# A change to a kernel

A Trainium2 kernel in raw Bass for eight cores. Each change is traced through the code before it is run; then its result is given, and at the end why.

## The inputs

From the reference program:

~~~python
D_MODEL = 2048
BATCH = 4
SEQ = 4096
DEPTH = 1
D_MIX = D_MODEL
D_GLA = D_MIX // 2
D_SWA = D_MIX - D_GLA
GLA_HEADS = 4
GLA_DK = D_GLA // 2 // GLA_HEADS
GLA_DV = D_GLA // GLA_HEADS
GLA_KW = GLA_HEADS * GLA_DK
GATE_RANK = 16
GATE_TAU = 16.0
GLA_CHUNK = 64
SWA_HEAD_DIM = 64
SWA_Q_HEADS = D_SWA // SWA_HEAD_DIM
SWA_KV_HEADS = 2
SWA_GROUP = SWA_Q_HEADS // SWA_KV_HEADS
SWA_KVW = SWA_KV_HEADS * SWA_HEAD_DIM
WINDOW = 128
D_FF = 4 * D_MODEL
SPLITS = (GLA_KW, GLA_KW, D_GLA, D_GLA, GATE_RANK, D_SWA, SWA_KVW, SWA_KVW)
D_IN = sum(SPLITS)
ALPHA = (2 * DEPTH) ** 0.25
BETA = (8 * DEPTH) ** -0.25
LN_EPS = 1e-5
RMS_EPS = 1e-5
kernel_name = "hybrid_gla_swa_sink_deepnorm"
def setup_inputs(seed: int = 0) -> dict:
    key = jax.random.key(seed)
    ks = jax.random.split(key, 12)
    f32 = jnp.float32
    x = jax.random.normal(ks[0], (BATCH, SEQ, D_MODEL), f32)
    col_scale = np.concatenate([np.full((s,), BETA if i in (2, 6, 7) else 1.0, np.float32)
                                for i, s in enumerate(SPLITS)])
    w_in = jax.random.normal(ks[1], (DEPTH, D_MODEL, D_IN), f32) * (D_MODEL ** -0.5) * jnp.asarray(col_scale)
    w_gk2 = jax.random.normal(ks[2], (DEPTH, GATE_RANK, GLA_KW), f32) * (GATE_RANK ** -0.5)
    b_gk = 0.1 * jax.random.normal(ks[3], (DEPTH, GLA_KW), f32)
    gla_norm_w = 1.0 + 0.02 * jax.random.normal(ks[4], (DEPTH, GLA_DV), f32)
    swa_sinks = 0.5 * jax.random.normal(ks[5], (DEPTH, SWA_Q_HEADS), f32)
    w_out = jax.random.normal(ks[6], (DEPTH, D_MIX, D_MODEL), f32) * (D_MIX ** -0.5) * BETA
    ln1_g = 1.0 + 0.02 * jax.random.normal(ks[7], (DEPTH, D_MODEL), f32)
    ln1_b = 0.02 * jax.random.normal(ks[8], (DEPTH, D_MODEL), f32)
    w_up = jax.random.normal(ks[9], (DEPTH, D_MODEL, D_FF), f32) * (D_MODEL ** -0.5)
    w_down = jax.random.normal(ks[10], (DEPTH, D_FF, D_MODEL), f32) * (D_FF ** -0.5) * BETA
    k2 = jax.random.split(ks[11], 2)
    ln2_g = 1.0 + 0.02 * jax.random.normal(k2[0], (DEPTH, D_MODEL), f32)
    ln2_b = 0.02 * jax.random.normal(k2[1], (DEPTH, D_MODEL), f32)
    return {"x": x, "w_in": w_in, "w_gk2": w_gk2, "b_gk": b_gk, "gla_norm_w": gla_norm_w,
            "swa_sinks": swa_sinks, "w_out": w_out, "ln1_g": ln1_g, "ln1_b": ln1_b,
            "w_up": w_up, "w_down": w_down, "ln2_g": ln2_g, "ln2_b": ln2_b}
~~~

## The kernel

This version passes the check below. Parts that the changes do not touch are left out, as marked.

~~~python
import contextlib
import numpy as np
import concourse.bass as bass
import concourse.mybir as mybir
from concourse.bass_utils import run_bass_kernel_spmd
F32 = mybir.dt.float32
BF16 = mybir.dt.bfloat16
AF = mybir.ActivationFunctionType
ALU = mybir.AluOpType
D = 2048
NTOK = 2048
NT = 1024
# ... lines 13 to 15 left out
RMS_EPS = 1e-5
# ... lines 17 to 27 left out
class Prog:
# ... lines 29 to 69 left out
    def add(self, eng, fn, reads=(), writes=(), stream=None):
# ... lines 71 to 105 left out
        for key, (val, d) in best.items():
# ... lines 107 to 109 left out
            waits.append(d)
# ... lines 111 to 121 left out
    def emit(self, block, sems_eng, sems_stream):
# ... lines 123 to 128 left out
        def run(h, e):
            for op in self.ops[e]:
                for d in op.waits:
                    sem = sems_stream[d.stream] if d.stream is not None else sems_eng[d.eng]
# ... lines 133 to 152 left out
def drive(main, *lights):
    debt = [0.0 for _ in lights]
    while advance(main):
        for i, (g, rate) in enumerate(lights):
            debt[i] += rate
            while debt[i] >= 1.0:
                debt[i] -= 1.0
                if not advance(g):
                    debt[i] = -1e9
def build_program():
# ... lines 163 to 166 left out
    xT_own = din("xT_own", [16, 128, 2048])
    xT_prev = din("xT_prev", [16, 128, 2048])
    w_kv = din("w_kv", [128, 4608])
    w_qs = din("w_qs", [4, 128, 4096])
    w_gla = din("w_gla", [12, 128, 4096])
# ... lines 172 to 184 left out
    with es:
# ... lines 186 to 188 left out
        XR = [sb(f"xreg{i}", [128, 16384], BF16) for i in range(2)]
        RA = sb("racc", [128, 32768], BF16)
        EX = sb("rext", [128, 8192], BF16)
        EY = sb("rexu", [128, 4096], BF16)
        ident_b = sb("ident_b", [128, 128], BF16)
        ones_b = sb("ones_b", [128, 64], BF16)
        masks_b = sb("masks_b", [128, 4, 128], BF16)
        pat_f = sb("pat_f", [128, 512], F32)
        wgk2_b = sb("wgk2_b", [128, 512], BF16)
        negb = sb("negb", [128, 4], F32)
        normw_bc = sb("normw_bc", [128, 256], F32)
        sinkexp = sb("sinkexp", [128, 8], F32)
        ksT = sb("ksT", [128, 2, 1152], BF16)
        vs = sb("vs", [128, 9, 128], BF16)
        tmpr_t = sb("tmpr", [128, 2, 512], F32)
        S_f = sb("S_f", [128, 4, 256], F32)
        S_b = sb("S_b", [128, 4, 256], BF16)
        negcC = sb("negcC", [128, 4, 8], F32)
        eC = sb("eC", [128, 4, 8], F32)
# ... lines 208 to 212 left out
        def f32v(reg, off, n):
            return reg[:, off:off + 2 * n].bitcast(F32)
        c_f = f32v(RA, 0, 4096).rearrange("p (h t) -> p h t", h=4)
        tmpf = [f32v(RA, 8192 + i * 1024, 512) for i in range(4)]
        qsT = [RA[:, 12288 + i * 4096: 12288 + (i + 1) * 4096].rearrange("p (c t) -> p c t", c=4) for i in range(2)]
        ktT = [RA[:, 20480 + i * 1024: 20480 + (i + 1) * 1024] for i in range(2)]
        qtT = [RA[:, 22528 + i * 1024: 22528 + (i + 1) * 1024] for i in range(2)]
        kd_tok = [RA[:, 24576 + i * 1024: 24576 + (i + 1) * 1024].rearrange("p (t d) -> p t d", d=128) for i in range(2)]
        v_tok = [r.rearrange("p (t e) -> p t e", e=256) for r in (RA[:, 26624:28672], EY[:, 2048:4096])]
        gw = f32v(RA, 28672, 2048).rearrange("p (t e) -> p t e", e=256)
        PT = [EX[:, i * 512:(i + 1) * 512] for i in range(8)]
        swtmp = [f32v(EX, 4096 + i * 1024, 512) for i in range(2)]
        kdT = [EX[:, 6144 + i * 512: 6144 + (i + 1) * 512] for i in range(2)]
        At4 = [EX[:, 7168 + i * 512: 7168 + (i + 1) * 512] for i in range(2)]
        gla_h = [EY[:, 1024 + i * 256:1280 + i * 256] for i in range(4)]
        gkloT = EY[:, 0:1024]
        vsT_h = [tmpr_t[:, i, 0:256].bitcast(BF16) for i in range(2)]
# ... lines 230 to 235 stand in the diff
        acc = [f32v(RA, t * 4096, 2048) for t in range(8)]
        def record(P, wplan):
            T = P.t
            wlog = []
            bank_ctr = [0]
            def next_bank():
                i = bank_ctr[0] % 8
                bank_ctr[0] += 1
                return ps[i]
            small_ctr = [0]
            def next_small(n=1):
                if n > 1 and small_ctr[0] % n:
                    small_ctr[0] += n - small_ctr[0] % n
                i = small_ctr[0] % 64
                small_ctr[0] += n
                return small[:, i:i + n]
            def mm(out, lhsT, rhs, start, stop):
                P.add("pe", lambda h: h.matmul(out, lhsT=lhsT, rhs=rhs, start=start, stop=stop), [lhsT, rhs], [out])
            def tr(out, in_):
                P.add("pe", lambda h: h.transpose(out, in_, ident_b[:]), [in_, ident_b[:]], [out])
            def act(out, in_, func, bias=None, scale=None, accum_out=None):
                kw = {}
                rd = [in_]
                wr = [out]
                if bias is not None:
                    kw["bias"] = bias
                    if not isinstance(bias, float):
                        rd.append(bias)
                if scale is not None:
                    kw["scale"] = scale
                    if not isinstance(scale, float):
                        rd.append(scale)
                if accum_out is not None:
                    kw["accum_out"] = accum_out
                    wr.append(accum_out)
                P.add("act", lambda h: h.activation(out, in_, func, **kw), rd, wr)
            def tt(out, in0, in1, op):
                P.add("dve", lambda h: h.tensor_tensor(out, in0, in1, op), [in0, in1], [out])
            def ts(out, in0, s1, s2, op0, op1):
                rd = [in0] + [s for s in (s1, s2) if s is not None and not isinstance(s, float)]
                P.add("dve", lambda h: h.tensor_scalar(out, in0, s1, s2, op0, op1), rd, [out])
            def stt(out, in0, scalar, in1, op0, op1):
                rd = [in0, in1] + ([] if isinstance(scalar, float) else [scalar])
                P.add("dve", lambda h: h.scalar_tensor_tensor(out, in0, scalar, in1, op0, op1), rd, [out])
            def cp(eng, out, in_):
                if eng == "act":
                    P.add("act", lambda h: h.copy(out, in_), [in_], [out])
                else:
                    P.add(eng, lambda h: h.tensor_copy(out, in_), [in_], [out])
            def memset(out, v):
                P.add("dve", lambda h: h.memset(out, v), [], [out])
            def dma(q, stream, out, in_, reads, writes):
                P.add(q, lambda h: h.dma_start(out=out, in_=in_), reads, writes, stream=stream)
# ... lines 289 to 291 left out
            def alloc_w(j):
                while len(walloc) <= j:
                    _, nk, ncols = wplan[len(walloc)]
# ... lines 295 to 298 left out
                    walloc.append((lo, lo + n))
# ... lines 300 to 308 left out
                    src_ap, nk, ncols = wplan[j]
                    out = w_view(lo, nk, ncols)
                    dma("pool", f"w{j % 6}", out, src_ap.rearrange("p (k n) -> p k n", n=ncols), [], [out])
                    wissued[0] += 1
            def load_w(src_ap, nk, ncols):
                i = len(wlog)
                wlog.append((src_ap, nk, ncols))
                if wplan is None:
                    return i, w_view(0, nk, ncols)
                issue_w()
                assert wissued[0] > i
                return i, w_view(alloc_w(i)[0], nk, ncols)
            def release_w(i):
                if wplan is not None:
# ... lines 323 to 330 stand in the diff
                        xq.append((f"x{half * 4 + kg}", out, piece))
            def issue_x(n):
# ... lines 333 to 353 stand in the diff
                first_own = p == 2
                tok0 = pi * NT
                xT = XV[p % 2]
                mixT = XV[(p + 1) % 2]
                def proj_fm(wv, c0, m, half, bk):
                    for kc in range(16):
                        mm(bk[0:m, :], wv[:, kc, c0:c0 + m], xT[:, kc, half * 512:(half + 1) * 512], kc == 0, kc == 15)
                def proj_tm(wv, c0, n, t, out_ap):
                    for kc in range(16):
                        mm(out_ap, xT[:, kc, t * 128:(t + 1) * 128], wv[:, kc, c0:c0 + n], kc == 0, kc == 15)
# ... lines 364 to 426 stand in the diff
                        bkb = next_bank()[:, :].bitcast(BF16)
# ... lines 428 to 445 stand in the diff
                            act(tf[:, j * 128:(j + 1) * 128], c_f[:, h, cj * 128:(cj + 1) * 128], AF.Exp,
                                bias=negcC[:, h, cj:cj + 1], scale=1.0 / 16.0)
                        tt(kdT[half], bk[:, :], tf, ALU.mult)
                    def v_step(tq):
                        bk = next_bank()
                        for j in range(2):
                            proj_tm(wv, 0, 256, tq * 2 + j, bk[:, j * 256:(j + 1) * 256])
                        cp("dve" if tq % 2 else "act", v_tok[hb][:, tq * 2:tq * 2 + 2, :], bk[:, :].rearrange("p (t e) -> p t e", t=2))
                    k_step(0)
                    yield
# ... lines 456 to 485 stand in the diff
                        for j in range(2):
                            proj_tm(wg, 0, 256, tq * 2 + j, bk[:, j * 256:(j + 1) * 256])
                        tf = tmpf[2 + tq % 2]
                        act(tf, bk[:, :], AF.Exp, scale=-1.0)
                        act(tf, tf, AF.Ln, bias=1.0)
                        act(tf, tf, AF.Exp, scale=-1.0)
                        tt(tf, tf, bk[:, :], ALU.mult)
                        tt(gw[:, tq * 2:tq * 2 + 2, :], tf.rearrange("p (t e) -> p t e", t=2),
                           normw_bc[:].unsqueeze(1).to_broadcast([128, 2, 256]), ALU.mult)
                        if tq == 3:
                            release_w(gi)
                        yield
                def gla_chunks(h):
# ... lines 499 to 546 stand in the diff
                        for c in range(4):
                            bk = next_bank()
                            proj_fm(wq2[c // 2][1], (c % 2) * 128, 128, half, bk)
                            cp("dve" if c % 2 else "act", qsT[g][:, c, half * 512:(half + 1) * 512], bk[:, :])
                            if half == 1 and c % 2:
                                release_w(wq2[c // 2][0])
                            yield
                def swa_blocks(g):
                    def st1(b):
                        for pq in range(2):
                            for kb in range(2):
                                bk = next_bank()
                                kcol = (b + kb) * 128
                                mm(bk[:, :], ksT[pq * 64:(pq + 1) * 64, g, kcol:kcol + 128],
                                   qsT[g][pq * 64:(pq + 1) * 64, :, b * 128:(b + 1) * 128], True, True)
                                mi = 1 if kb == 1 else (3 if (first_own and b == 0) else 2)
                                pt = PT[(b % 2) * 4 + pq * 2 + kb]
                                act(pt, bk[:, :], AF.Exp, scale=0.125)
                                ptv = pt.rearrange("p (c t) -> p c t", c=4)
                                tt(ptv, ptv, masks_b[:, mi, :].unsqueeze(1).to_broadcast([128, 4, 128]), ALU.mult)
                    def st2(b):
                        bn_ = next_bank()
                        bd_ = next_bank()
                        for pq in range(2):
                            for kb in range(2):
                                mm(bn_[pq * 64:(pq + 1) * 64, :], vs[:, b + kb, g * 64:(g + 1) * 64],
                                   PT[(b % 2) * 4 + pq * 2 + kb], kb == 0, kb == 1)
                        for pq in range(2):
                            for kb in range(2):
                                mm(bd_[pq * 64:(pq + 1) * 64, :], ones_b[:, :], PT[(b % 2) * 4 + pq * 2 + kb], kb == 0, kb == 1)
                        sw = swtmp[b % 2]
                        tt(sw.rearrange("p (c t) -> p c t", c=4), bd_[:, :].rearrange("p (c t) -> p c t", c=4),
                           sinkexp[:, g * 4:(g + 1) * 4].unsqueeze(2).to_broadcast([128, 4, 128]), ALU.add)
                        act(sw, sw, AF.Ln)
                        act(sw, sw, AF.Exp, scale=-1.0)
                        tt(mixT[:, 8 + 4 * g: 12 + 4 * g, b * 128:(b + 1) * 128],
                           bn_[:, :].rearrange("p (c t) -> p c t", c=4), sw.rearrange("p (c t) -> p c t", c=4), ALU.mult)
                    st1(0)
                    yield
                    for b in range(8):
                        if b + 1 < 8:
                            st1(b + 1)
                            yield
                        st2(b)
                        yield
                def carry():
                    for g in range(2):
# ... lines 594 to 615 stand in the diff
                old = chain(*late)
                late.clear()
                drive(misc(), (old, 1.0))
                drive(old)
                def load_res(t):
                    dma("sp", f"z{t}", acc[t], x_own[tok0 + t * 128: tok0 + (t + 1) * 128, :], [], [acc[t]])
                drive(swa_proj(0))
                b0, b1 = swa_blocks(0), swa_blocks(1)
                g0, g1, g2, g3 = [gla_chunks(h) for h in range(4)]
                drive(gla_proj(0), (b0, 0.75))
                drive(gla_proj(1), (b0, 0.4), (g0, 1.0))
                drive(g0)
                drive(gla_proj(2), (b0, 0.3), (g1, 1.0))
                drive(g1)
                drive(b0)
                drive(gla_proj(3), (g2, 1.0))
                drive(g2)
# ... lines 633 to 643 left out
                drive(qs1)
                drive(g3)
                wo = {}
                wov = {}
                for q in range(4):
                    for kh in range(2):
                        if q < 2:
                            wo[q, kh], wov[q, kh] = load_w(w_out[q * 2 + kh], 8, 512)
                        else:
                            lo = (q - 2) * 8192 + kh * 4096
                            out = XR[p % 2][:, lo:lo + 4096].rearrange("p (k n) -> p k n", n=512)
                            dma("pool", f"wo{q * 2 + kh}", out, w_out[q * 2 + kh].rearrange("p (k n) -> p k n", n=512), [], [out])
                            wov[q, kh] = out
                def op_unit(q, t):
                    bk = next_bank()
                    for kc in range(16):
                        mm(bk[:, :], mixT[:, kc, t * 128:(t + 1) * 128], wov[q, kc // 8][:, kc % 8, :], kc == 0, kc == 15)
                    zq = acc[t][:, q * 512:(q + 1) * 512]
                    stt(zq, zq, ALPHA, bk[:, :], ALU.mult, ALU.add)
                    P.add("dve", lambda hh, o=bnst[:, t, q, :], i=zq: hh.bn_stats(o, i), [zq], [bnst[:, t, q, :]])
                def stats(t):
                    mv = next_small(2)
                    st = bnst[:, t].rearrange("p a b -> p (a b)")
                    P.add("dve", lambda hh, o=mv, i=st: hh.bn_aggr(o, i), [st], [mv])
                    ln_ = next_small()
                    act(ln_, mv[:, 1:2], AF.Ln, bias=LN_EPS)
                    rs = next_small()
                    act(rs, ln_, AF.Exp, scale=-0.5)
                    return mv[:, 0:1], rs
                def centre(t, mu):
                    stt(acc[t], acc[t], mu, gbc, ALU.subtract, ALU.mult)
                def rescale(t, rs):
                    stt(acc[t], acc[t], rs, bbc, ALU.mult, ALU.add)
# ... lines 677 to 679 left out
                def to_x1T(t):
                    xb = x1b[t % 2]
                    for g8 in range(2):
                        bkb = next_bank()[:, :].bitcast(BF16)
                        for j in range(8):
                            dc = g8 * 8 + j
                            tr(bkb[:, j * 128:(j + 1) * 128], xb[:, dc * 128:(dc + 1) * 128])
                        cp("act", mixT[:, g8 * 8:(g8 + 1) * 8, t * 128:(t + 1) * 128],
                           bkb.rearrange("p (k t) -> p k t", k=8))
                def ln1(t):
                    mu, rs = stats(t)
                    centre(t, mu)
                    rescale(t, rs)
                    act(x1b[t % 2], acc[t], AF.Copy)
                    yield
                    yield
                    to_x1T(t)
                    yield
                def ln2(t):
                    mu, rs = stats(t)
# ... lines 700 to 713 left out
                for q in range(4):
                    for t in range(4):
# ... lines 716 to 726 left out
                        if q == 3:
                            lns.append(ln1(t))
                for q in range(2):
# ... lines 730 to 732 left out
                    release_w(wo[q, 0])
                    release_w(wo[q, 1])
                for t in range(4, 8):
# ... lines 736 to 738 left out
                    lns.append(ln1(t))
                hdn = XV[p % 2]
                def up_unit(wv, fcl, fc, half):
                    bk = next_bank()
                    for kc in range(16):
                        mm(bk[:, :], wv[:, kc, fcl * 128:(fcl + 1) * 128], mixT[:, kc, half * 512:(half + 1) * 512], kc == 0, kc == 15)
                    tf = tmpr[half]
                    act(tf, bk[:, :], AF.Relu)
                    tt(hdn[:, fc, half * 512:(half + 1) * 512], tf, tf, ALU.mult)
                def up_w(s, u):
                    return load_w(w_up[s * 8 + u], 16, 256)
                for s in range(4):
                    u0 = 0
                    if s == 0:
                        u0 = 3
                        first = [up_w(0, u) for u in range(u0)]
                        for half in range(2):
                            for u in range(u0):
# ... lines 757 to 761 left out
                                if half == 1:
                                    release_w(first[u][0])
                    for u in range(u0, 8):
                        wi, wv = up_w(s, u)
# ... lines 766 to 768 left out
                        release_w(wi)
                    if s == 0:
                        load_affine(1)
                    if s == 3 and pi == 0:
                        queue_xT(xT_own, 1, (p + 1) % 2)
                    def down_unit(q, t, wd):
                        bk = next_bank()
                        for fc in range(16):
                            mm(bk[:, :], hdn[:, fc, t * 128:(t + 1) * 128], wd[fc // 8][1][:, fc % 8, :], fc == 0, fc == 15)
                        zq = acc[t][:, q * 512:(q + 1) * 512]
                        if s == 0:
                            stt(zq, zq, ALPHA, bk[:, :], ALU.mult, ALU.add)
                        else:
                            tt(zq, zq, bk[:, :], ALU.add)
                        if s == 3:
                            P.add("dve", lambda hh, o=bnst[:, t, q, :], i=zq: hh.bn_stats(o, i), [zq], [bnst[:, t, q, :]])
                    def down_w(q):
                        return [load_w(w_down[s * 8 + q * 2 + fh], 8, 512) for fh in range(2)]
                    rows = s == 3 and pi == 1
                    for q in range(2 if rows else 4):
                        wd = down_w(q)
                        issue_x(2)
                        for t in range(8):
                            down_unit(q, t, wd)
                            if s == 3 and q == 3:
                                g = ln2(t)
                                advance(g)
                                lns.append(g)
                                if t % 3:
                                    late_step()
                        release_w(wd[0][0])
                        release_w(wd[1][0])
                    if rows:
                        wds = [down_w(q) for q in (2, 3)]
                        for t in range(8):
                            for i in range(2):
                                down_unit(2 + i, t, wds[i])
                            drive(ln2(t))
                        for wd in wds:
# ... lines 808 to 814 stand in the diff
        plan = record(Prog(), None)
        P = Prog()
        record(P, plan)
        for s in P.streams:
            sems_stream[s] = es.enter_context(nc.semaphore(f"sem_{s}"))
        block = es.enter_context(nc.Block())
        P.emit(block, sems_eng, sems_stream)
    return nc
def host_layout(x, w_in, w_gk2, b_gk, gla_norm_w, swa_sinks, w_out, ln1_g, ln1_b, w_up, w_down, ln2_g, ln2_b):
    f = np.float32
    w = np.asarray(w_in[0], f)
    qg, kg, vg, gg = w[:, 0:512], w[:, 512:1024], w[:, 1024:2048], w[:, 2048:3072]
    gk = w[:, 3072:3088]
    qs, ks, vsw = w[:, 3088:4112], w[:, 4112:4240], w[:, 4240:4368]
# ... lines 829 to 831 left out
    w_kv = tiles(np.concatenate([ks, vsw], axis=1), 16, 256)[0]
# ... lines 833 to 840 left out
    w_gla = np.concatenate(gla, axis=0)
# ... lines 842 to 856 left out
    common = {
        "w_kv": np.concatenate([w_kv, w_gk1.reshape(128, 512)], axis=1),
        "w_qs": tiles(qs, 16, 256),
        "w_gla": w_gla,
# ... lines 861 to 873 left out
    def pieces(rows):
        return np.ascontiguousarray(rows.reshape(4, 512, 4, 4, 128).transpose(0, 2, 4, 3, 1).reshape(16, 128, 2048))
    for c in range(8):
        b, half = c // 2, c % 2
# ... lines 878 to 880 left out
        m["xT_own"] = pieces(own)
        m["xT_prev"] = pieces(xs[b, 0:NTOK]) if half == 1 else np.zeros((16, 128, 2048), f)
        prev0 = prev if half == 1 else np.zeros((128, 128), f)
        m["masks"] = np.ascontiguousarray(np.concatenate([causal, cur, prev, prev0], axis=1))
        in_maps.append(m)
# ... lines 886 to 894 left out
        b, half = c // 2, c % 2
        out[b, half * NTOK:(half + 1) * NTOK] = res.results[c]["y"]
    return out
~~~

## The check

Each version is built for the chip and then run in the instruction-level simulator with its race detector on. The run must end, and the outputs must be finite and agree with the reference within bounds. A version can fail by a data race, a semaphore race, a deadlock, NaN or inf, wrong values, a read of memory that it has not written, or a refusal by the build. The simulator fills memory that was never written with NaN and refuses most reads of bytes that still belong to an earlier tile. The race detector takes semaphore waits and drains, with what follows from them, as order. Queue order serves between TensorE's matmuls and transposes, except in the row-tile case below; on another engine it does not order a compute instruction's write after an earlier compute instruction's read, whatever the distance. It also counts as data races, when nothing orders them, two engines on one PSUM bank and 32-partition quadrant, reads included; two matmuls from different row tiles of one tiling mode into one bank and quadrant; and two Pool instructions in which different Q7 cores both read or both write the same 16 partitions, the cores being counted from each operand's start partition. A wait on an engine's compute instruction covers its earlier compute instructions. Most reads of SBUF or PSUM bytes last written under another tensor's name are refused, padding included.

## Change 1, to the kernel above

~~~diff
--- before.py
+++ after.py
@@ -230,6 +230,11 @@
         junk = tmpr_t[:, 0, 0:128].bitcast(BF16)
         tmpr = [tmpr_t[:, i, :] for i in range(2)]
         x1b = [EY[:, i * 2048:(i + 1) * 2048] for i in range(2)]
+        x_tok = RA[:, 12288:28672].rearrange("p (t e) -> p t e", e=2048)
+        kd_all = RA[:, 28672:32768].rearrange("p (t e) -> p t e", e=512)
+        kd_tmp = [EY[:, 1024 + i * 512:1536 + i * 512] for i in range(4)]
+        m_late = f32v(XR[1], 0, 8192).rearrange("p (k e) -> p k e", e=512)
+        m_all = EX[:, :].rearrange("p (k e) -> p k e", e=512)
         gbc = f32v(EX, 0, 2048)
         bbc = f32v(EX, 4096, 2048)
         XV = [XR[i][:, :].rearrange("p (k t) -> p k t", k=16) for i in range(2)]
@@ -323,8 +328,8 @@
                     wrel.add(i)
                     issue_w()
             xq = []
-            def queue_xT(src, pi, reg):
-                for half in range(2):
+            def queue_xT(src, pi, reg, halves=(0, 1)):
+                for half in halves:
                     for kg in range(4):
                         out = XV[reg][:, kg * 4:(kg + 1) * 4, half * 512:(half + 1) * 512]
                         piece = src[pi * 8 + half * 4 + kg].rearrange("p (k t) -> p k t", k=4)
@@ -333,21 +338,18 @@
                 for _ in range(min(n, len(xq))):
                     s, out, in_ = xq.pop(0)
                     dma("pool", s, out, in_, [], [out])
-            queue_xT(xT_prev, 0, 0)
-            issue_x(4)
+            queue_xT(xT_prev, 1, 1, (1, 0))
             dma("pool", "c0", wgk2_b[:], w_gk2, [], [wgk2_b[:]])
             dma("pool", "c1", ident_b[:], ident_in, [], [ident_b[:]])
             dma("sp", "c2", negb[:], b_gk, [], [negb[:]])
             dma("sp", "c3", pat_f[:], scanpat, [], [pat_f[:]])
             dma("sp", "c4", normw_bc[:], normw.partition_broadcast(128), [], [normw_bc[:]])
             dma("sp", "c5", sinkexp[:], sinks, [], [sinkexp[:]])
-            memset(S_f[:], 0.0)
-            memset(S_b[:], 0.0)
             memset(ones_b[:], 1.0)
-            memset(ksT[:], 0.0)
-            memset(vs[:], 0.0)
             ts(negb[:], negb[:], -1.0, None, ALU.mult, ALU.bypass)
             late = []
+            prev_w = []
+            prev_k = []
             def do_pass(p):
                 full = p >= 2
                 pi = p % 2
@@ -364,63 +366,94 @@
                 def ks_copies(bk, c0, n):
                     for g in range(2):
                         for d in range(2):
-                            cp("dve" if g == d else "act", ksT[d * 64:(d + 1) * 64, g, c0:c0 + n], bk[g * 64:(g + 1) * 64, 0:n])
+                            cp("dve" if g else "act", ksT[d * 64:(d + 1) * 64, g, c0:c0 + n], bk[g * 64:(g + 1) * 64, 0:n])
+                def gk_unit(wg1, half):
+                    hs = slice(half * 512, (half + 1) * 512)
+                    bk = next_bank()
+                    for j in range(4):
+                        for i in range(4):
+                            mm(bk[32 * i:32 * (i + 1), :], wg1[:, 4 * i + j, :], xT[:, 4 * i + j, hs], j == 0, j == 3)
+                    cp("act", gkloT[:, hs], bk[:, :])
+                def decay_unit(half):
+                    hs = slice(half * 512, (half + 1) * 512)
+                    for h in range(4):
+                        bk = next_bank()
+                        mm(bk[:, :], wgk2_b[:, h * 128:(h + 1) * 128], gkloT[:, hs], True, True)
+                        tf = tmpf[(h * 2 + half) % 4]
+                        act(tf, bk[:, :], AF.Exp, bias=negb[:, h:h + 1], scale=-1.0)
+                        act(tf, tf, AF.Ln, bias=1.0)
+                        P.add("dve", lambda hh, o=c_f[:, h, hs], d0=pat_f[:, :], d1=tf:
+                              hh.tensor_tensor_scan(o, d0, d1, 0.0, ALU.mult, ALU.add), [pat_f[:, :], tf],
+                              [c_f[:, h, hs]])
                 def misc():
-                    need = full or pi == 1
-                    if need:
-                        w1i, wall = load_w(w_kv, 1, 4608)
-                        w1 = wall[:, 0, 0:4096].rearrange("p (k n) -> p k n", n=256)
-                        wg1 = wall[:, 0, 4096:4608].rearrange("p (k n) -> p k n", n=32)
-                    else:
-                        w1i, wg1 = load_w(w_kv[:, 4096:4608], 16, 32)
+                    w1i, wall = load_w(w_kv, 1, 4608)
+                    w1 = wall[:, 0, 0:4096].rearrange("p (k n) -> p k n", n=256)
+                    wg1 = wall[:, 0, 4096:4608].rearrange("p (k n) -> p k n", n=32)
                     issue_x(8)
                     for half in range(2):
-                        hs = slice(half * 512, (half + 1) * 512)
+                        gk_unit(wg1, half)
+                        bv = next_bank()
+                        proj_fm(w1, 128, 128, half, bv)
+                        cp("dve", vsT_h[half], bv[:, :])
+                        yield
+                        decay_unit(half)
+                        yield
                         bk = next_bank()
+                        proj_fm(w1, 0, 128, half, bk)
+                        ks_copies(bk, 128 + half * 512, 512)
+                        yield
+                        bkb = next_bank()[:, :].bitcast(BF16)
                         for j in range(4):
-                            for i in range(4):
-                                mm(bk[32 * i:32 * (i + 1), :], wg1[:, 4 * i + j, :], xT[:, 4 * i + j, hs], j == 0, j == 3)
-                        cp("act", gkloT[:, hs], bk[:, :])
-                        if not full:
-                            yield
-                        if full:
-                            bv = next_bank()
-                            proj_fm(w1, 128, 128, half, bv)
-                            cp("dve", vsT_h[half], bv[:, :])
-                            yield
-                        elif pi == 1 and half == 1:
-                            bk = next_bank()
-                            for kc in range(16):
-                                mm(bk[:, 0:128], w1[:, kc, 0:128], xT[:, kc, 896:1024], kc == 0, kc == 15)
-                            ks_copies(bk, 1024, 128)
-                            bk = next_bank()
-                            proj_tm(w1, 128, 128, 7, bk[:, 0:128])
-                            cp("act", vs[:, 8, :], bk[:, 0:128])
-                            yield
-                        for h in range(4):
-                            bk = next_bank()
-                            mm(bk[:, :], wgk2_b[:, h * 128:(h + 1) * 128], gkloT[:, hs], True, True)
-                            tf = tmpf[(h * 2 + half) % 4]
-                            act(tf, bk[:, :], AF.Exp, bias=negb[:, h:h + 1], scale=-1.0)
-                            act(tf, tf, AF.Ln, bias=1.0)
-                            P.add("dve", lambda hh, o=c_f[:, h, hs], d0=pat_f[:, :], d1=tf:
-                                  hh.tensor_tensor_scan(o, d0, d1, 0.0, ALU.mult, ALU.add), [pat_f[:, :], tf],
-                                  [c_f[:, h, hs]])
-                        if full:
-                            yield
-                            bk = next_bank()
-                            proj_fm(w1, 0, 128, half, bk)
-                            ks_copies(bk, 128 + half * 512, 512)
-                            yield
-                            bkb = next_bank()[:, :].bitcast(BF16)
-                            for j in range(4):
-                                tr(bkb[:, j * 128:(j + 1) * 128], vsT_h[half][:, j * 128:(j + 1) * 128])
-                            cp("act", vs[:, 1 + half * 4: 5 + half * 4, :], bkb[:, 0:512].rearrange("p (t e) -> p t e", t=4))
+                            tr(bkb[:, j * 128:(j + 1) * 128], vsT_h[half][:, j * 128:(j + 1) * 128])
+                        cp("act", vs[:, 1 + half * 4: 5 + half * 4, :], bkb[:, 0:512].rearrange("p (t e) -> p t e", t=4))
                         yield
                     release_w(w1i)
                     ts(negcC[:].rearrange("p h c -> p (h c)"),
                        c_f.rearrange("p h (c t) -> p (h c) t", t=128)[:, :, 127], -1.0 / 16.0, None, ALU.mult, ALU.bypass)
                     act(eC[:].rearrange("p h c -> p (h c)"), negcC[:].rearrange("p h c -> p (h c)"), AF.Exp)
+                def x_rows(half, kg2):
+                    for tq in range(4):
+                        t = half * 4 + tq
+                        bkb = next_bank()[:, :].bitcast(BF16)
+                        for j in range(8):
+                            tr(bkb[:, j * 128:(j + 1) * 128], xT[:, kg2 * 8 + j, t * 128:(t + 1) * 128])
+                        cp("act" if tq % 2 else "dve", x_tok[:, t, kg2 * 1024:(kg2 + 1) * 1024], bkb)
+                def suffix_unit(half):
+                    ts(negcC[:, :, half * 4:half * 4 + 4],
+                       c_f.rearrange("p h (c t) -> p h c t", t=128)[:, :, half * 4:half * 4 + 4, 127],
+                       -1.0 / 16.0, None, ALU.mult, ALU.bypass)
+                    for j in range(half * 4 + 3, half * 4 - 1, -1):
+                        if j < 7:
+                            tt(negcC[:, :, j], negcC[:, :, j], negcC[:, :, j + 1], ALU.add)
+                        elif pi == 0:
+                            tt(negcC[:, :, j], negcC[:, :, j], eC[:, :, 0], ALU.add)
+                def k_late(half, wks):
+                    def rows(h):
+                        bkb = next_bank()[:, :].bitcast(BF16)
+                        for j in range(4):
+                            tr(bkb[:, j * 128:(j + 1) * 128], kd_tmp[h][:, j * 128:(j + 1) * 128])
+                        cp("dve" if h % 2 else "act", kd_all[:, half * 4:(half + 1) * 4, h * 128:(h + 1) * 128],
+                           bkb[:, 0:512].rearrange("p (t d) -> p t d", t=4))
+                    for h in range(4):
+                        bk = next_bank()
+                        proj_fm(wks[h][1], 0, 128, half, bk)
+                        tf = tmpf[h]
+                        for j in range(4):
+                            cj = half * 4 + j
+                            act(tf[:, j * 128:(j + 1) * 128], c_f[:, h, cj * 128:(cj + 1) * 128], AF.Exp,
+                                bias=negcC[:, h, cj:cj + 1], scale=1.0 / 16.0)
+                        tt(kd_tmp[h], bk[:, :], tf, ALU.mult)
+                        if h:
+                            rows(h - 1)
+                    rows(3)
+                def m_unit(dc):
+                    bk = next_bank()
+                    for t in range(8):
+                        mm(bk[:, :], x_tok[:, t, dc * 128:(dc + 1) * 128], kd_all[:, t, :], t == 0, t == 7)
+                    if pi == 1:
+                        cp("act" if dc % 2 else "dve", m_late[:, dc, :], bk[:, :])
+                    else:
+                        tt(m_all[:, dc, :], m_late[:, dc, :], bk[:, :], ALU.add)
                 def gla_proj(h):
                     hb = h % 2
                     def kd_transposes(half):
@@ -428,18 +461,14 @@
                         for j in range(4):
                             tr(bkb[:, j * 128:(j + 1) * 128], kdT[half][:, j * 128:(j + 1) * 128])
                         cp("act", kd_tok[hb][:, half * 4:(half + 1) * 4, :], bkb[:, 0:512].rearrange("p (t d) -> p t d", t=4))
-                    if full:
-                        ki, wkq = load_w(w_gla[h * 3], 32, 128)
-                        wk, wq = wkq[:, 0:16], wkq[:, 16:32]
-                    else:
-                        ki, wk = load_w(w_gla[h * 3][:, 0:2048], 16, 128)
+                    ki, wkq = load_w(w_gla[h * 3], 32, 128)
+                    wk, wq = wkq[:, 0:16], wkq[:, 16:32]
                     def k_step(half):
                         bk = next_bank()
                         proj_fm(wk, 0, 128, half, bk)
-                        if full:
-                            tf = tmpf[half]
-                            act(tf, c_f[:, h, half * 512:(half + 1) * 512], AF.Exp, scale=1.0 / 16.0)
-                            tt(ktT[hb][:, half * 512:(half + 1) * 512], bk[:, :], tf, ALU.mult)
+                        tf = tmpf[half]
+                        act(tf, c_f[:, h, half * 512:(half + 1) * 512], AF.Exp, scale=1.0 / 16.0)
+                        tt(ktT[hb][:, half * 512:(half + 1) * 512], bk[:, :], tf, ALU.mult)
                         tf = tmpf[2 + half]
                         for j in range(4):
                             cj = half * 4 + j
@@ -456,30 +485,23 @@
                     k_step(1)
                     kd_transposes(0)
                     yield
-                    if full:
-                        for half in range(2):
-                            bk = next_bank()
-                            proj_fm(wq, 0, 128, half, bk)
-                            tf = tmpf[half]
-                            act(tf, c_f[:, h, half * 512:(half + 1) * 512], AF.Exp, scale=-1.0 / 16.0)
-                            stt(qtT[hb][:, half * 512:(half + 1) * 512], bk[:, :], 128.0 ** -0.5, tf, ALU.mult, ALU.mult)
-                            if half == 0:
-                                kd_transposes(1)
-                            else:
-                                release_w(ki)
-                            yield
-                    else:
-                        release_w(ki)
+                    for half in range(2):
+                        bk = next_bank()
+                        proj_fm(wq, 0, 128, half, bk)
+                        tf = tmpf[half]
+                        act(tf, c_f[:, h, half * 512:(half + 1) * 512], AF.Exp, scale=-1.0 / 16.0)
+                        stt(qtT[hb][:, half * 512:(half + 1) * 512], bk[:, :], 128.0 ** -0.5, tf, ALU.mult, ALU.mult)
+                        if half == 0:
+                            kd_transposes(1)
+                        else:
+                            release_w(ki)
+                        yield
                     vi, wv = load_w(w_gla[h * 3 + 1], 16, 256)
                     for tq in range(4):
                         v_step(tq)
-                        if tq == 0 and not full:
-                            kd_transposes(1)
                         if tq == 3:
                             release_w(vi)
                         yield
-                    if not full:
-                        return
                     gi, wg = load_w(w_gla[h * 3 + 2], 16, 256)
                     for tq in range(4):
                         bk = next_bank()
@@ -499,48 +521,42 @@
                     hb = h % 2
                     def chunk(t):
                         half = t // 4
-                        if full:
-                            bo = next_bank()
-                            mm(bo[:, 0:256], At4[half][:, (t % 4) * 128:(t % 4 + 1) * 128], v_tok[hb][:, t, :], True, False)
-                            mm(bo[:, 0:256], qtT[hb][:, t * 128:(t + 1) * 128], S_b[:, h, :], False, True)
+                        bo = next_bank()
+                        mm(bo[:, 0:256], At4[half][:, (t % 4) * 128:(t % 4 + 1) * 128], v_tok[hb][:, t, :], True, False)
+                        mm(bo[:, 0:256], qtT[hb][:, t * 128:(t + 1) * 128], S_b[:, h, :], False, True)
                         bu = next_bank()
                         mm(bu[:, 0:256], kd_tok[hb][:, t, :], v_tok[hb][:, t, :], True, True)
                         stt(S_f[:, h, :], S_f[:, h, :], eC[:, h, t:t + 1], bu[:, 0:256], ALU.mult, ALU.add)
-                        if full:
-                            ss = next_small()
-                            act(junk, bo[:, 0:256], AF.Square, accum_out=ss)
-                            cp("act", S_b[:, h, :], S_f[:, h, :])
-                            ln_ = next_small()
-                            act(ln_, ss, AF.Ln, bias=RMS_EPS, scale=1.0 / 256.0)
-                            rs = next_small()
-                            act(rs, ln_, AF.Exp, scale=-0.5)
-                            stt(gla_h[t % 4], bo[:, 0:256], rs, gw[:, t, :], ALU.mult, ALU.mult)
-                        elif t == 7 and pi == 1:
-                            cp("act", S_b[:, h, :], S_f[:, h, :])
+                        ss = next_small()
+                        act(junk, bo[:, 0:256], AF.Square, accum_out=ss)
+                        cp("act", S_b[:, h, :], S_f[:, h, :])
+                        ln_ = next_small()
+                        act(ln_, ss, AF.Ln, bias=RMS_EPS, scale=1.0 / 256.0)
+                        rs = next_small()
+                        act(rs, ln_, AF.Exp, scale=-0.5)
+                        stt(gla_h[t % 4], bo[:, 0:256], rs, gw[:, t, :], ALU.mult, ALU.mult)
                     def tpose(t):
                         bkb = next_bank()[:, :].bitcast(BF16)
                         for ec in range(2):
                             tr(bkb[:, ec * 128:(ec + 1) * 128], gla_h[t % 4][:, ec * 128:(ec + 1) * 128])
                         cp("act" if t % 2 else "dve", mixT[:, 2 * h:2 * h + 2, t * 128:(t + 1) * 128],
                            bkb[:, 0:256].rearrange("p (e t) -> p e t", e=2))
-                    if full:
-                        for half in range(2):
-                            bk = next_bank()
-                            for j in range(4):
-                                t = half * 4 + j
-                                mm(bk[:, j * 128:(j + 1) * 128], ktT[hb][:, t * 128:(t + 1) * 128],
-                                   qtT[hb][:, t * 128:(t + 1) * 128], True, True)
-                            tt(At4[half].rearrange("p (c t) -> p c t", c=4), bk[:, :].rearrange("p (c t) -> p c t", c=4),
-                               masks_b[:, 0, :].unsqueeze(1).to_broadcast([128, 4, 128]), ALU.mult)
-                        yield
+                    for half in range(2):
+                        bk = next_bank()
+                        for j in range(4):
+                            t = half * 4 + j
+                            mm(bk[:, j * 128:(j + 1) * 128], ktT[hb][:, t * 128:(t + 1) * 128],
+                               qtT[hb][:, t * 128:(t + 1) * 128], True, True)
+                        tt(At4[half].rearrange("p (c t) -> p c t", c=4), bk[:, :].rearrange("p (c t) -> p c t", c=4),
+                           masks_b[:, 0, :].unsqueeze(1).to_broadcast([128, 4, 128]), ALU.mult)
+                    yield
                     for t in range(8):
-                        if full and t:
+                        if t:
                             tpose(t - 1)
                         chunk(t)
                         yield
-                    if full:
-                        tpose(7)
-                        yield
+                    tpose(7)
+                    yield
                 def swa_proj(g):
                     wq2 = [load_w(w_qs[g * 2 + pr], 16, 256) for pr in range(2)]
                     for half in range(2):
@@ -594,22 +610,52 @@
                         cp("dve", ksT[:, g, 0:128], ksT[:, g, 1024:1152])
                     cp("dve", vs[:, 0, :], vs[:, 8, :])
                 if not full:
-                    drive(misc())
-                    if p == 0:
+                    if pi == 1:
+                        prev_w.append(load_w(w_kv[:, 4096:4608], 16, 32))
+                        issue_x(4)
+                        kvi, wkv = load_w(w_kv[:, 0:4096], 16, 256)
+                        prev_k.extend(load_w(w_gla[h * 3][:, 0:2048], 16, 128) for h in range(4))
+                        issue_x(4)
                         dma("pool", "c6", masks_b[:].rearrange("p a b -> p (a b)"), masks, [], [masks_b[:]])
-                    queue_xT(xT_prev if p == 0 else xT_own, 1 - pi, (p + 1) % 2)
-                    last = None
-                    for h in range(4):
-                        issue_x(2)
-                        if last is None:
-                            drive(gla_proj(h))
-                        else:
-                            drive(gla_proj(h), (last, 1.5))
-                            drive(last)
-                        last = gla_chunks(h)
-                    drive(last)
+                        queue_xT(xT_prev, 0, 0, (1, 0))
+                        issue_x(8)
+                    gi, wg1 = prev_w.pop()
+                    for half in (1, 0):
+                        x_rows(half, 0)
+                        gk_unit(wg1, half)
+                        decay_unit(half)
+                        suffix_unit(half)
+                        x_rows(half, 1)
+                        k_late(half, prev_k)
+                        if pi == 1 and half == 1:
+                            bk = next_bank()
+                            for kc in range(16):
+                                mm(bk[:, 0:128], wkv[:, kc, 0:128], xT[:, kc, 896:1024], kc == 0, kc == 15)
+                            ks_copies(bk, 0, 128)
+                            bk = next_bank()
+                            proj_tm(wkv, 128, 128, 7, bk[:, 0:128])
+                            cp("act", vs[:, 0, :], bk[:, 0:128])
+                            release_w(kvi)
+                    release_w(gi)
                     if pi == 1:
-                        carry()
+                        cp("dve", eC[:, :, 0], negcC[:, :, 0])
+                        prev_w.append(load_w(w_kv[:, 4096:4608], 16, 32))
+                    else:
+                        for wi, _ in prev_k:
+                            release_w(wi)
+                        wvs = [load_w(w_gla[h * 3 + 1], 16, 256) for h in range(4)]
+                        queue_xT(xT_own, 0, 0)
+                        issue_x(8)
+                    for dc in range(16):
+                        m_unit(dc)
+                    if pi == 0:
+                        for h in range(4):
+                            bk = next_bank()
+                            for kc in range(16):
+                                mm(bk[:, 0:256], m_all[:, kc, h * 128:(h + 1) * 128], wvs[h][1][:, kc, :], kc == 0, kc == 15)
+                            cp("dve", S_f[:, h, :], bk[:, 0:256])
+                            cp("act", S_b[:, h, :], S_f[:, h, :])
+                            release_w(wvs[h][0])
                     return
                 if first_own:
                     act(sinkexp[:], sinkexp[:], AF.Exp)
@@ -808,7 +854,7 @@
                             release_w(wd[0][0])
                             release_w(wd[1][0])
                 late.extend(lns)
-            for p in range(4):
+            for p in (1, 0, 2, 3):
                 do_pass(p)
             P.add("sp", lambda h: h.nop(), [T("stream", f"y{t}") for t in range(8)], [])
             return wlog
~~~

### Trace

1. The hunks in order.
   - Views: `x_tok` is RA 12288:28672, `kd_all` is RA 28672:32768, `kd_tmp` is EY 1024:3072, `m_late` is all of XR[1] as fp32, `m_all` is all of EX.
   - `queue_xT` gains `halves`. The first queue loads `xT_prev` block 1 into XR[1], half 1 first.
   - The memsets of S_f, S_b, ksT and vs go. `prev_w` and `prev_k` appear.
   - `ks_copies` picks its engine by g. `misc` is split into `gk_unit` and `decay_unit`.
   - New: `x_rows`, `suffix_unit`, `k_late`, `m_unit`.
   - `gla_proj` and `gla_chunks` keep only their full branches.
   - The non-full pass is rewritten: weights, decays, M, then S at pi 0.
   - Pass order becomes (1, 0, 2, 3).

2. View bounds. c_f takes RA 0:8192 and tmpf takes 8192:12288. x_tok is 8·2048 = 16384 elements, ending at 28672. kd_all is 8·512 = 4096, ending at 32768. kd_tmp ends at 1024+4·512 = 3072 of 4096, above gkloT (0:1024). m_late is 8192 fp32 = 16384 bf16, exactly XR[1]. m_all is 16·512 = 8192, exactly EX. Views live at the same time are disjoint, and no new tensor is allocated.

3. Does m_late destroy an xT still needed? In p=1, xT is XV[1]. Its last readers are `x_rows`, `gk_unit`, `k_late` and the ks/vs projections, all recorded before `for dc in range(16)`. `m_unit` reads only x_tok and kd_all. Pass 0 reads XV[0]; its `queue_xT(xT_own, 0, 0)` follows the half loop, so XR[0] is overwritten after its readers in record order. p=2 then uses XR[0] as xT and XR[1] as mixT; m_late was read in pass 0. The copies list `[in_]` and `[out]` through `P.add`, so these hazards are declared.

4. Removed memsets: who writes the bytes first?
   - S_f: `cp("dve", S_f[:, h, :], bk[:, 0:256])` for h 0..3 in pass 0, before the first `stt` of `chunk`. S_b follows it.
   - ksT columns 0:128: `ks_copies(bk, 0, 128)` covers g, d in {0,1}, hence all 128 partitions and both g. Columns 128:1152 come from `misc`, c0 = 128 and 640.
   - vs slot 0: `vs[:, 0, :]` from token tile 7 of pass 1. Slots 1..8 come from `misc`.

   All are complete before `swa_blocks`. The dropped `carry()` is replaced by direct writes to slot 0. The carry between passes 2 and 3 is in lines left out and is not in the diff.

5. `ks_copies` and the PSUM rule. The Trainium skill's PSUM page says two engines on one bank and one 32-partition quadrant collide, reads included. ACT now reads g=0 (partitions 0-63) and DVE reads g=1 (64-127), so the quadrants differ.

6. Transposes. `x_rows` half 1, kg2 0, t=4: eight bf16 transposes of 128 columns fill 1024·2 = 2048 bytes, one bank. Column j·128 holds feature block kg2·8+j, copied to x_tok[:, 4, 0:1024]. The last trip is half 0, t=3, kg2 1, writing 1024:2048. Each bank is read by one engine. Transposes are unit step and even length, so each element lands at its own address. `k_late` transposes kd_tmp[h-1] after head h, and rows(3) closes; kd_all[:, half·4..+4, h·128..] is covered for both halves and all four heads before the first m_unit.

7. Decay algebra. c_f is the per-128-chunk cumulative sum. Pass 1, half 1: negcC[4..7] = -cEnd/16. For j=7 nothing is added; for j=6, 5, 4 the entry j+1 is added. Half 0: j=3 adds negcC[4], already accumulated, down to j=0. The exponent c_i/16 + negcC[j] is then the decay from token i to the block's end. `cp("dve", eC[:, :, 0], negcC[:, :, 0])` saves the total; in pass 0, j=7 adds it, before anything else writes eC. Does half 1 read the unwritten c_f half 0? The slice `[:, :, half * 4:half * 4 + 4, 127]` takes only chunks 4..7. The exponents are nonpositive up to rounding, so no overflow. `misc` rewrites all of negcC and eC in pass 2.

8. Product algebra. M[d, h·128+k] = sum over t of x_tok[:, t, dc]ᵀ kd_all[:, t, :]. N is 512 fp32, one bank, start at t=0 and stop at t=7. m_all = m_late + bank: one PSUM input, legal for VectorE. S_h = sum over kc of m_all[:, kc, h·128..+128]ᵀ wv[:, kc, :] gives [128 k, 256 v], the same sum as kdᵀ(xWv) reassociated. Rounding moves from v in bf16 to x and M in bf16, of the same relative size, with fp32 accumulation. On half-0 cores xT_prev is zero, so kd, M and S are zero and finite.

9. Weight ring. New sizes: 512, 4096, 4×2048, 512, then 4×4096. Offsets: 0, 512, 4608, 6656, 8704, 10752, 12800, ending at 13312. The ring size is in lines left out; the passing `wds` keeps four 4096 tiles live, so it holds at least 16384. With 16384, load 7 wraps to 0:4096 and 8..10 take 4096:16384. Loads 0 and 1 are released in pass 1; load 6 and prev_k (2..5) are released before `wvs` is requested. Everything fits, so `assert wissued[0] > i` holds. Load 11 (4608) goes to 0 after the wv releases. Two 4096s follow, then a wrap to 0 realigns the ring before any point with four live tiles.

10. Streams: can load 6 on `w0` be in flight with load 0? Seven loads total 13312 elements, so they may be issued together; the old first six totalled 14848 and a seventh needed 18944. The DMA page warns that two DMAs in flight on one semaphore let a wait pass early. The code that would order one stream is left out. The printed passing version, however, queues x0 for XR[1] after pass 0's `misc`, with no Pool operation before it shown to depend on the readers of the first x0 and no shared bytes. With the race detector on, that passes only if reuse of a stream is ordered. The same ordering serves load 6, and also the immediate `queue_xT(xT_prev, 0, 0, (1, 0)); issue_x(8)`, which reuses x4..x7 and x0..x3. This closes by inference, not by a printed line.

11. Deadlock and queues. Every wait comes from an operation recorded earlier. The Pool queue's new waits are on earlier transfers or on readers recorded before them, so no cycle forms. c0 and c1 are queued before the first load. c6 precedes pass 2, where masks_b is first read. In p=2 `issue_x(8)` in `misc` finds an empty queue, and xT_own was issued in pass 0. For p=3, `queue_xT(xT_own, 1, (p + 1) % 2)` is unchanged.

12. DVE chains. `suffix_unit` has back-to-back read-after-write on negcC. The vector page says the DRAIN does not make that safe; the operands are declared to `P.add`, whose waits cover tracked hazards such as centre then rescale on acc. The two-step record sees the same load order, and prev_w and prev_k are fresh in each `record`.

13. Weighing. No certain fault was found. The riskiest new access is the seventh weight load sharing `w0`, closed only by the x-stream reuse that the passing version already makes. Next is m_late over XR[1], closed by the reads all being recorded before `m_unit(dc)`. The forecast is a pass, with the remaining doubt on the unseen stream and ring code.

Verdict before the run: it passes the check (chance of passing: 80 in 100).

### Result

The version passed the check. It also gave the right result on a Trainium2 chip.

## Why change 1 passed

A near version failed with a data race:

~~~text
PsumBankConflict: PSUM bank conflict (core 0): DVE READ(ps6) and the earlier Activation READ(ps6) both use PSUM bank 6, partitions 0-31, and nothing orders them: the earlier instruction is Activation instruction #136 and engine DVE is only synchronized with Activation instructions through #135.
Prior Instruction I-16400 : ACT TensorCopy out=[dt.bfloat16@S_b_set:[[1024, 128], [1, 256]]] in=[dt.float32@ps6_set:[[512, 128], [1, 256]]] 
Current Instruction I-19361 : DVE TensorCopy out=[dt.float32@S_f_set:[[1024, 128], [1, 256]]] in=[dt.float32@ps6_set:[[512, 128], [1, 256]]]  update:S[sem_dve]++1
~~~

From that version to this one:

~~~diff
--- before.py
+++ after.py
@@ -367,5 +367,5 @@
                     for g in range(2):
                         for d in range(2):
-                            cp("dve" if g == d else "act", ksT[d * 64:(d + 1) * 64, g, c0:c0 + n], bk[g * 64:(g + 1) * 64, 0:n])
+                            cp("dve" if g else "act", ksT[d * 64:(d + 1) * 64, g, c0:c0 + n], bk[g * 64:(g + 1) * 64, 0:n])
                 def gk_unit(wg1, half):
                     hs = slice(half * 512, (half + 1) * 512)
@@ -655,5 +655,5 @@
                                 mm(bk[:, 0:256], m_all[:, kc, h * 128:(h + 1) * 128], wvs[h][1][:, kc, :], kc == 0, kc == 15)
                             cp("dve", S_f[:, h, :], bk[:, 0:256])
-                            cp("act", S_b[:, h, :], bk[:, 0:256])
+                            cp("act", S_b[:, h, :], S_f[:, h, :])
                             release_w(wvs[h][0])
                     return
~~~

The easiest break is the new S copy in pass 0. `cp("dve", S_f[:, h, :], bk[:, 0:256])` reads a PSUM bank. The next copy is on ACT and reads `S_f[:, h, :]`, which is SBUF. It needs the DVE result, so it is ordered after it, and the bank has a single reader.

In the near version the ACT copy read `bk[:, 0:256]` itself. Two reads with separate destinations share no written bytes, and the message says nothing ordered them. The pair is head 0's. Pass 1 takes 60 banks (2·21, 2 for ks and vs, 16 for M) and pass 0 takes 58 before S; 118 mod 8 is 6, the reported ps6.

The deciding rule is in the check's text and the PSUM skill page: two engines on one bank and quadrant conflict, reads included. The page measured wrong read data on trn2.

The other hunk applies the same rule. With `"dve" if g else "act"`, ACT reads partitions 0-63 and DVE reads 64-127. The message does not name these copies, and `g == d` also stands in the passing kernel. What protected it there is not printed; likely the tracker ordered the two writes into the same `ksT` columns. Removing only this hunk was not run.

The trace in hindsight. The forecast was right. Recounted, one clause is false: step 8 lists x in bf16 as a place the rounding moves to, but `xT` is a bf16 view in both versions and the transpose passes it on uncast, so the rounding moves only from v to M. It does not touch the forecast. Step 5 stated the deciding rule and applied it to `ks_copies`, but the S copies, where the near version broke, were never tested against it. Step 4 says only "S_b follows it", and step 13 ranks the `w0` load as riskiest instead. The pass rests on a line the trace did not examine.

Step 9 assumed a ring of 16384. Step 10 inferred stream ordering from the passing kernel, and step 12 relied on the waits of `P.add`. All three lean on left-out lines. The result settles in the simulator the `w0` and x-stream reuse, the ring fit and the removed memsets. The chip run adds a right result, not proof of order.

To carry over. When a change copies one PSUM bank out on two engines, check that the second copy reads the first one's SBUF output, that the engines read different 32-partition quadrants, or that a wait or what follows from one orders the two copies in some other way; dependencies on written bytes need not order two reads.
